# A change to a kernel

A Trainium2 kernel in raw Bass. Each change is traced through the code before it is run; then its result is given, and at the end why.

## The inputs

From the reference program:

~~~python
D_MODEL = 1024
BATCH = 1
SEQ = 256
DEPTH = 2
DEC_BATCH = 8
DEC_SEQ = 16
PAST_LEN = 512
CHUNK = 64
N_A_LAYERS = DEPTH // 2
N_B_LAYERS = DEPTH - N_A_LAYERS
RWKV_HEAD = 64
RWKV_HEADS = D_MODEL // RWKV_HEAD
DECAY_LORA = 64
AAA_LORA = 64
GATE_LORA = 128
GN_EPS = 64e-5
DIFF_HEADS = 8
DIFF_DH = D_MODEL // (2 * DIFF_HEADS)
ROT_DIM = DIFF_DH // 4
ROPE_THETA = 500000.0
Q_BLOCK = 128
SUBLN_EPS = 1e-5
PEER_HEADS = 8
PEER_KEYS = 128
PEER_EXPERTS = PEER_KEYS * PEER_KEYS
PEER_DKEY = 256
PEER_DHALF = PEER_DKEY // 2
PEER_TOPK = 16
PEER_ROWS = 64
DN_ALPHA = (2.0 * DEPTH) ** 0.25
DN_BETA = (8.0 * DEPTH) ** -0.25
LN_EPS = 1e-5
kernel_name = "yoco_rwkv7_diffattn_peer_stream_step"
F32 = jnp.float32
~~~

The reference program's inputs, by name, type and shape:

~~~text
x_prompt: float32 [1, 256, 1024]
x_sample: float32 [8, 16, 1024]
state_wkv: float32 [1, 8, 16, 64, 64]
state_shift: float32 [1, 8, 1, 1024]
cache_k: float32 [8, 512, 8, 2, 64]
cache_v: float32 [8, 512, 8, 128]
rwkv_mu: float32 [1, 6, 1024]
rwkv_w_rkv: float32 [1, 3, 1024, 1024]
rwkv_w0: float32 [1, 1024]
rwkv_w1: float32 [1, 1024, 64]
rwkv_w2: float32 [1, 64, 1024]
rwkv_a0: float32 [1, 1024]
rwkv_a1: float32 [1, 1024, 64]
rwkv_a2: float32 [1, 64, 1024]
rwkv_g1: float32 [1, 1024, 128]
rwkv_g2: float32 [1, 128, 1024]
rwkv_k_k: float32 [1, 1024]
rwkv_k_a: float32 [1, 1024]
rwkv_r_k: float32 [1, 16, 64]
rwkv_lnx_g: float32 [1, 1024]
rwkv_lnx_b: float32 [1, 1024]
rwkv_w_out: float32 [1, 1024, 1024]
w_kv: float32 [1024, 2048]
diff_w_q: float32 [1, 1024, 1024]
diff_lambda: float32 [1, 4, 64]
diff_subln_g: float32 [1, 128]
diff_w_o: float32 [1, 1024, 1024]
ln_mix_g: float32 [2, 1024]
ln_mix_b: float32 [2, 1024]
ln_ffn_g: float32 [2, 1024]
ln_ffn_b: float32 [2, 1024]
peer_w_query: float32 [2, 1024, 2048]
peer_sub_keys: float32 [2, 2, 128, 128]
peer_u: float32 [2, 16384, 1024]
peer_v: float32 [2, 16384, 1024]
~~~

## The kernel

This version passes the check below. Parts that the changes do not touch are left out, as marked.

~~~python
import math
from contextlib import ExitStack, contextmanager
import numpy as np
import concourse.bass as bass
from concourse import mybir
F32 = mybir.dt.float32
U32 = mybir.dt.uint32
I32 = mybir.dt.int32
ALU = mybir.AluOpType
ACT = mybir.ActivationFunctionType
AX = mybir.AxisListType
P = 128
D = 1024
KD = D // P
# ... lines 15 to 18 left out
TOK = TILES * P
L = 16
NCH = P // L
H, N = 16, 64
# ... lines 23 to 36 left out
    at, where = 0, {}
# ... lines 38 to 75 left out
    def by(self, n=1):
        self.made += n
        return self.sem, n
    def at(self, n):
        return self.sem, self.base + n
# ... lines 81 to 89 left out
    def sig(self, name):
        if name not in self.signals:
            self.signals[name] = Signal(self.ctx, self.nc, name)
        return self.signals[name]
# ... lines 94 to 105 left out
    before = [s.made for s in counted]
# ... lines 107 to 126 left out
class Operands:
    NAMES = ("a", "r", "B", "k", "v", "e_end", "B_end", "K_end")
    def __init__(self, core, ctx, name, parts, side="left"):
        self.core = core
# ... lines 131 to 142 left out
    def at(self, name, cols):
        part, first = divmod(cols.start, HALF)
        return self.tile[:, part, self.NAMES.index(name), first:first + cols.stop - cols.start]
def rwkv_operands(core, io):
# ... lines 147 to 149 left out
    with ExitStack() as ctx:
# ... lines 151 to 158 left out
        xT, dxT = sb("xT", [P, KD, TOK + DEC_BATCH]), sb("dxT", [P, KD, TOK])
        mixed = sb("mixed", [P, 2, KD, TOK])
# ... lines 161 to 163 left out
        hidden = sb("hidden", [P, TOK])
# ... lines 165 to 186 left out
        with nc.Block(no_gpsimd_drain=True) as block:
# ... lines 188 to 242 left out
            def _(pe):
# ... lines 244 to 246 left out
                def lora(m):
# ... lines 248 to 250 left out
                    out = aux[0:n, "wag".index(m) % 2, 0:TOK]
# ... lines 252 to 300 left out
                for i in range(KD):
# ... lines 302 to 305 left out
                    pe.transpose(aux[:, i % 2, TOK:TOK + DEC_BATCH], shift_rows[:, i * P:(i + 1) * P],
# ... lines 307 to 328 left out
            def _(act):
# ... lines 330 to 332 left out
                def inner(m, f):
# ... lines 334 to 337 left out
                    act.activation(hidden[0:n, :], aux[0:n, i % 2, 0:TOK], f).then_inc(*hid_done.by())
# ... lines 339 to 355 left out
                for i in range(KD):
                    act.wait_ge(*xT_psum.at(i + 1))
                    act.copy(xT[:, i, :], aux[:, i % 2, 0:TOK + DEC_BATCH]).then_inc(*xT_done.by())
# ... lines 359 to 396 left out
            def _(dve):
                own = in_order(dve, dve_steps)
                s_cur = xT[:, :, SEQ:TOK].rearrange("p k (b s) -> p k b s", s=DEC_SEQ)
                s_dx = dxT[:, :, SEQ:TOK].rearrange("p k (b s) -> p k b s", s=DEC_SEQ)
                wide = lambda x: x.unsqueeze(2).broadcast_to([P, H, N])
                def mix(m):
# ... lines 403 to 405 left out
                    for i in range(KD):
                        c = PLAN[j][1] * KD + i
                        ins = dve.scalar_tensor_tensor(mixed[:, j % 2, i, :], dxT[:, i, :], mu_cols[:, c:c + 1], xT[:, i, 0:TOK], ALU.mult, ALU.add)
# ... lines 409 to 466 left out
                own(dve.tensor_tensor(s_dx[:, :, :, 0], xT[:, :, TOK:], s_cur[:, :, :, 0], ALU.subtract))
# ... lines 468 to 489 left out
def wkv_chunks(core, ops, w, t):
# ... lines 491 to 495 left out
    with ExitStack() as ctx:
# ... lines 497 to 521 left out
        with nc.Block(no_gpsimd_drain=True) as block:
# ... lines 523 to 527 left out
            def _(pe):
# ... lines 529 to 556 left out
                def squares(g, out, left, right):
                    for h in range(GH):
                        mm = pe.matmul(bank[out][:, h * P:(h + 1) * P], left[:, h], right[:, h])
# ... lines 560 to 612 left out
                for g in range(NG + 1):
                    front, b = g < NG, g - 1
                    back = b >= 0
                    if front:
                        features(g)
                    if back:
# ... lines 619 to 622 left out
                    if back:
# ... lines 624 to 626 left out
                    if back:
# ... lines 628 to 630 left out
                    if back:
# ... lines 632 to 634 left out
                    if back:
# ... lines 636 to 638 left out
                    if back:
# ... lines 640 to 642 left out
                    if back:
# ... lines 644 to 646 left out
                    if back:
                        state_terms(b, 1)
            @block.scalar
            def _(act):
# ... lines 651 to 656 left out
                for g in range(NG + 1):
                    front, b = g < NG, g - 1
                    back = b >= 0
# ... lines 660 to 674 left out
                    if back:
# ... lines 676 to 680 left out
                    if back:
# ... lines 682 to 684 left out
                    if back:
                        terms(b, 1)
            @block.vector
            def _(dve):
# ... lines 689 to 711 left out
                for g in range(NG + 1):
                    front, b = g < NG, g - 1
                    back = b >= 0
                    if back:
# ... lines 716 to 721 left out
                    if back:
# ... lines 723 to 725 left out
                    if back:
# ... lines 727 to 731 left out
                    if back:
# ... lines 733 to 773 left out
def wkv_states(core, io, w, t, beside):
# ... lines 775 to 778 left out
    PAIRS, PH2 = H // 2, H // 4
    half = lambda r: slice(r * N, (r + 1) * N)
    with ExitStack() as ctx:
        Yt = ctx.enter_context(nc.sbuf_tensor(f"Yt_{t}", [P, PAIRS, P], F32))
# ... lines 783 to 787 left out
        before = lambda c, q: start[:, q // PH2, c, q % PH2, :] if sample else G[:, c, q, :]
# ... lines 789 to 963 left out
def layer_norm_roots(core, act, mv, rstd, tiles=range(TILES)):
# ... lines 965 to 967 left out
def project_and_norm(core, io, actT, weight, layer, name, tiles):
    nc = core.nc
    with ExitStack() as ctx:
# ... lines 971 to 980 left out
        with nc.Block(no_gpsimd_drain=True) as block:
            @block.sync
            def _(sp):
                for k in range(KD // 2):
                    sp.dma_start(wt[:, 2 * k:2 * k + 2, :], weight[k]).then_inc(*pn_w[k].by(16))
# ... lines 986 to 1032 left out
                dve.wait_ge(*lam_exp.at(1))
                own(dve.tensor_tensor(neg_lam[:], dot[:, 1:2], dot[:, 0:1], ALU.subtract))
                own(dve.tensor_scalar(neg_lam[:], neg_lam[:], -LAM_INIT, None, ALU.add))
        core.end_stage()
def top16(dve, steps, passed, values, places, source):
    own = in_order(dve, steps)
    dve.sem_inc(*passed.by())
    for v, s in zip(values, source):
        ins = dve.max(v[:, 0:8], s)
    own(ins)
    dve.sem_inc(*passed.by())
    for v, p, s in zip(values, places, source):
        dve.max_index(p[:, 0:8], v[:, 0:8], s)
    for v, s in zip(values, source):
        ins = dve.match_replace(s, v[:, 0:8], s, -3.0e38)
    own(ins)
    dve.sem_inc(*passed.by())
    for v, s in zip(values, source):
        ins = dve.max(v[:, 8:16], s)
    own(ins)
    dve.sem_inc(*passed.by())
    for v, p, s in zip(values, places, source):
        ins = dve.max_index(p[:, 8:16], v[:, 8:16], s)
    own(ins)
class Picks:
    HC = 2 * PH
    GROUP = 4
    def __init__(self, core, ctx, scores, layer):
        def sb(name, shape, dt=F32):
            return ctx.enter_context(core.nc.sbuf_tensor(f"pk_{name}_{layer}", shape, dt))
        HC = self.HC
        self.core, self.scores = core, scores
        self.best, self.best_at = sb("best", [P, TILES, HC, PTOP]), sb("best_at", [P, TILES, HC, PTOP], U32)
        self.best_at_f = sb("best_at_f", [P, HC, PTOP])
        self.top, self.top_at = sb("top", [P, PH, PTOP]), sb("top_at", [P, PH, PTOP], U32)
        self.found, self.gate, self.norm = sb("found", [P, 2, SLOTS]), sb("gate", [P, SLOTS]), sb("norm", [P, PH])
        self.gates = self.gate[:].rearrange("p (h k) -> p h k", k=PTOP)
        self.steps, self.passed = core.sig("choose_steps"), core.sig("passed")
        self.gate_arg, self.gate_exp, self.picked, self.turned = (core.sig(n) for n in ("gate_arg", "gate_exp", "picked", "turned"))
    def best_of(self, dve, t, group):
        heads = range(group * self.GROUP, (group + 1) * self.GROUP)
        top16(dve, self.steps, self.passed, [self.best[:, t, m, :] for m in heads],
              [self.best_at[:, t, m, :] for m in heads], [self.scores[:, t, m, :] for m in heads])
    def choose(self, dve, t):
        core, own = self.core, in_order(dve, self.steps)
        best, best_at, best_at_f, top, top_at, found = self.best[:, t], self.best_at[:, t], self.best_at_f, self.top, self.top_at, self.found
        digit, digit_f = (x.rearrange("p (c m) k -> p c (m k)", c=2) for x in (best_at, best))
        cand = self.scores[:, t].rearrange("p (h c) k -> p h (c k)", c=2)
        heads4 = [P, PH, PTOP, PTOP]
        two = best.rearrange("p (h c) k -> p h c k", c=2)
        dve.tensor_copy(best_at_f[:], best_at)
        own(dve.tensor_tensor(cand.rearrange("p h (i j) -> p h i j", j=PTOP), two[:, :, 0, :].unsqueeze(3).broadcast_to(heads4),
                              two[:, :, 1, :].unsqueeze(2).broadcast_to(heads4), ALU.add))
        top16(dve, self.steps, self.passed, [top[:, h, :] for h in range(PH)], [top_at[:, h, :] for h in range(PH)], [cand[:, h, :] for h in range(PH)])
        flat = top_at[:].rearrange("p h k -> p (h k)")
        dve.tensor_scalar(digit[:, 0, :], flat, 4, None, ALU.logical_shift_right)
        own(dve.tensor_scalar(digit[:, 1, :], flat, 15, None, ALU.bitwise_and))
        if t > 0:
            dve.wait_ge(*self.turned.at(t))
        own(dve.tensor_tensor(self.gates, top[:], top[:, :, 0:1].broadcast_to([P, PH, PTOP]), ALU.subtract))
        dve.sem_inc(*self.gate_arg.by())
        own(dve.tensor_copy(digit_f, digit))
        two_at = best_at_f[:].rearrange("p (h c) k -> p h c k", c=2)
        hot = cand.rearrange("p h (k j) -> p (h k) j", j=PTOP)
        hot4 = hot.rearrange("p (h k) j -> p h k j", k=PTOP)
        for c in range(2):
            own(dve.tensor_tensor(hot, core.const("iota").unsqueeze(1).broadcast_to([P, SLOTS, PTOP]),
                                  digit_f[:, c, :].unsqueeze(2).broadcast_to([P, SLOTS, PTOP]), ALU.is_equal))
            own(dve.tensor_tensor(hot4, hot4, two_at[:, :, c, :].unsqueeze(2).broadcast_to(heads4), ALU.mult))
            own(dve.tensor_reduce(found[:, c, :], hot, AX.X, ALU.add))
        dve.wait_ge(*self.gate_exp.at(t + 1))
        own(dve.tensor_reduce(self.norm[:], self.gates, AX.X, ALU.add))
        own(dve.reciprocal(self.norm[:], self.norm[:]))
        own(dve.tensor_tensor(self.gates, self.gates, self.norm[:].unsqueeze(2).broadcast_to([P, PH, PTOP]), ALU.mult))
        dve.sem_inc(*self.picked.by())
    def exponent(self, act, t):
        act.wait_ge(*self.gate_arg.at(t + 1))
        act.activation(self.gate[:], self.gate[:], ACT.Exp).then_inc(*self.gate_exp.by())
def experts(core, io, layer, xT):
    nc = core.nc
# ... lines 1113 to 1125 stand in the diff
        ring = sb("ring", [P, PLACES, 2 * D])
        area = sb("scores", [P, TILES * HC * PK])
        scores = area[:].rearrange("p (t m k) -> p t m k", t=TILES, m=HC)
        picks_in = area[:].rearrange("p (b q x) -> p b q x", b=2, q=QUARTERS)
        staging = sb("staging", [P, 2 * PK * QUARTER])
        picks_out = staging[:].rearrange("p (b i w) -> p b i w", b=2, i=PK)
        qT = staging[:, 0:8 * TOK].rearrange("p (m t) -> p m t", m=8)
        g, b, res = (staging[:, i * D:(i + 1) * D] for i in range(3))
        weight = sb("weight", [P, W_PLACES, CHUNK, TOK])
        keysT = sb("keysT", [P, 2, P])
        hot_a, hot_b = sb("hot_a", [P, 2, FOUR, P]), sb("hot_b", [P, 2, FOUR, P])
        slots = sb("slots", [P, 2, 3, P])
        stats, mv, rstd = sb("stats", [P, 2, 6]), sb("mv", [P, 2]), sb("rstd", [P, 1])
        acc = ctx.enter_context(nc.psum_tensor(f"ex_acc_{layer}", [P, 2 * TILES, HALF], F32))
        work = ctx.enter_context(nc.psum_tensor(f"ex_work_{layer}", [P, 2, HALF], F32))
        picks = Picks(core, ctx, scores, layer)
        came = [core.sig(f"loaded{i}") for i in range(PLACES)]
        keys_in, vec_in = core.sig("keys_in"), core.sig("vectors_in")
        q_psum, q_done, s_psum, s_done = core.sig("rows_psum"), core.sig("rows_copied"), core.sig("s_psum"), core.sig("ps_done")
        d_psum, d_done, v_psum, weighed = core.sig("dots_psum"), core.sig("dots_done"), core.sig("rows_summed"), core.sig("weighed")
# ... lines 1146 to 1164 stand in the diff
            freed.append(q_psum.at(2 * i + 2))
        U_PIECE, V_PIECE = {}, {}
        def expect_u(pair):
            U_PIECE[pair] = len(pieces)
            pieces.append(io["expert_u"][layer, pair])
            freed.append(d_psum.at(2 * pair + 2))
        def expect_v(at, pair):
            V_PIECE[at] = len(pieces)
            pieces.append(io["expert_v"][layer, pair])
            freed.append(v_psum.at(2 * at + 2))
        PAIRS = CHUNK // 2
        for pair in range(EARLY * PAIRS):
            expect_u(pair)
        for n in range(CHUNKS):
# ... lines 1179 to 1185 stand in the diff
        def sets_ahead(block):
            return [SETS * t + PER_BLOCK * (block - s) + i for t, s in enumerate(START) if s <= block < s + SETS // PER_BLOCK for i in range(PER_BLOCK)]
        with nc.Block(no_gpsimd_drain=True) as block:
            @block.sync
            def _(sp):
                loaded = [0]
                def load(upto):
                    for n in range(loaded[0], upto):
                        if n >= PLACES:
# ... lines 1195 to 1220 stand in the diff
                picks_of(1)
                for n in range(CHUNKS):
# ... lines 1223 to 1230 stand in the diff
                    for t in range(TILES):
                        sp.wait_ge(*normed.at(t + 1))
                        sp.dma_start(row_tile(io["y_prompt"], io["y_sample"], t), core.x_tok[:, t, :]).then_inc(*core.sig("stored").by(16))
                    sp.wait_ge(*core.sig("stored").at(16 * TILES))
            @block.tensor
            def _(pe):
                def key_products(q):
                    pe.wait_ge(*q_done.at(4 * q + 4))
                    if q == 0:
                        pe.wait_ge(*keys_in.at(16))
                    for t in range(TILES):
                        n = TILES * q + t
                        if n >= 6:
                            pe.wait_ge(*s_done.at(n - 5))
                        for m in range(4 * q, 4 * q + 4):
                            mm = pe.matmul(acc[:, n % 6, (m % 4) * P:(m % 4 + 1) * P], qT[:, m % 8, t * P:(t + 1) * P], keysT[:, m % 2, :])
                        mm.then_inc(*s_psum.by())
                def dots(i):
                    if i % 2 == 0:
                        pe.wait_ge(*ready(U_PIECE[i // 2]))
                    if i >= 2:
                        pe.wait_ge(*d_done.at(i - 1))
                    else:
                        pe.wait_ge(*q_done.at(HC))
                    u = tile(U_PIECE[i // 2]).rearrange("p (b k e) -> p b k e", b=2, k=KD)[:, i % 2]
                    for k in range(KD):
                        mm = pe.matmul(work[:, i % 2, 0:TOK], u[:, k, :], xT[:, k, :], start=(k == 0), stop=(k == KD - 1))
                    mm.then_inc(*d_psum.by())
                def turn_slots(t):
                    pe.wait_ge(*picks.picked.at(t + 1))
                    if t > 0:
                        pe.wait_ge(*turn_done.at(t))
                    for i, src in enumerate((picks.found[:, 0, :], picks.found[:, 1, :], picks.gate[:])):
                        mm = pe.transpose(acc[:, 0, i * P:(i + 1) * P], src, ident)
                    mm.then_inc(*picks.turned.by())
                def spread(n):
                    pe.wait_ge(*a_hot.at(n + 1))
                    pe.wait_ge(*b_hot.at(n + 1))
                    if n >= 5:
                        pe.wait_ge(*p_done.at(n - 4))
                    for i in range(FOUR):
                        mm = pe.matmul(acc[:, 1 + n % 5, i * P:(i + 1) * P], hot_a[:, n % 2, i, :], hot_b[:, n % 2, i, :])
                    mm.then_inc(*p_psum.by())
                def rows(n, i):
                    at = n * CHUNK + i
                    if i % 2 == 0:
                        pe.wait_ge(*ready(V_PIECE[at // 2]))
                    pe.wait_ge(*weighed.at(at + 1))
                    v = tile(V_PIECE[at // 2])[:, i % 2 * D:(i % 2 + 1) * D]
                    for t in range(TILES):
                        for h in range(2):
                            mm = pe.matmul(acc[:, 2 * t + h, :], weight[:, place(n), i, t * P:(t + 1) * P], v[:, h * HALF:(h + 1) * HALF],
                                           start=(at == 0), stop=(at == CHUNK * CHUNKS - 1))
                    mm.then_inc(*v_psum.by())
                for m in range(HC):
                    if m % 2 == 0:
                        pe.wait_ge(*ready(m // 2))
                    if m >= 2:
                        pe.wait_ge(*q_done.at(m - 1))
                    w = tile(m // 2).rearrange("p (k n) -> p k n", k=KD)
                    for k in range(KD):
                        mm = pe.matmul(work[:, m % 2, 0:TOK], w[:, k, (m % 2) * P:(m % 2 + 1) * P], xT[:, k, :], start=(k == 0), stop=(k == KD - 1))
                    mm.then_inc(*q_psum.by())
                    if m % 4 == 0 and m > 0:
                        key_products(m // 4 - 1)
                key_products(HC // 4 - 1)
                for i in range(EARLY * CHUNK):
                    if i + 2 in START:
                        turn_slots(START.index(i + 2))
                    for n in sets_ahead(i):
                        spread(n)
                    dots(i)
                pe.wait_ge(*p_done.at(SETS * TILES))
                for n in range(CHUNKS):
                    for i in range(CHUNK):
                        if EARLY + n < CHUNKS:
                            dots((EARLY + n) * CHUNK + i)
                        rows(n, i)
            @block.scalar
            def _(act):
                def copy_scores(q):
                    for t in range(TILES):
                        n = TILES * q + t
                        act.wait_ge(*s_psum.at(n + 1))
                        act.copy(scores[:, t, 4 * q:4 * q + 4, :].rearrange("p m k -> p (m k)"), acc[:, n % 6, :]).then_inc(*s_done.by())
# ... lines 1316 to 1325 stand in the diff
                    act.wait_ge(*picks.turned.at(t + 1))
                    if t >= 2:
                        act.wait_ge(*a_hot.at(SETS * (t - 1)))
                        act.wait_ge(*b_hot.at(SETS * (t - 1)))
                    act.copy(slots[:, t % 2].rearrange("p i w -> p (i w)"), acc[:, 0, 0:3 * P]).then_inc(*turn_done.by())
                def keep(n):
                    quarter, at = divmod(n, QUARTER // FOUR)
                    buf = quarter % 2
                    if at == 0 and quarter >= 2:
                        act.wait_ge(*p_out[buf].at(16 * (quarter // 2)))
                    act.wait_ge(*p_psum.at(n + 1))
                    act.copy(picks_out[:, buf, :, FOUR * at:FOUR * (at + 1)].rearrange("p i w -> p w i"),
                             acc[:, 1 + n % 5, :].rearrange("p (w i) -> p w i", w=FOUR)).then_inc(*p_done.by())
                    if at == QUARTER // FOUR - 1:
                        act.wait_ge(*p_done.at(n + 1))
                        act.dma_start(core.picks[quarter], picks_out[:, buf].rearrange("p i w -> p (i w)")).then_inc(*p_out[buf].by(16))
                for m in range(HC):
                    act.wait_ge(*q_psum.at(m + 1))
                    if m >= 8 and m % 4 == 0:
                        act.wait_ge(*s_psum.at(TILES * (m // 4 - 1)))
                    act.copy(qT[:, m % 8, :], work[:, m % 2, 0:TOK]).then_inc(*q_done.by())
                    if m % 4 == 0 and m > 0:
                        copy_scores(m // 4 - 1)
                copy_scores(HC // 4 - 1)
                for i in range(EARLY * CHUNK):
                    if i + 3 in START:
                        picks.exponent(act, START.index(i + 3))
                    if i + 2 in START:
                        copy_slots(START.index(i + 2))
                    for n in sets_ahead(i):
                        keep(n)
                    gelu(i)
                for i in range(EARLY * CHUNK, CHUNKS * CHUNK):
                    gelu(i)
                layer_norm_roots(core, act, mv, rstd)
            @block.vector
            def _(dve):
                own = in_order(dve, dve_steps)
                for q in range(HC // 4):
                    for t in range(TILES):
                        dve.wait_ge(*s_done.at(TILES * q + t + 1))
                        picks.best_of(dve, t, q)
                keys = core.const("keys_iota")
                for t in range(TILES):
                    picks.choose(dve, t)
                    dve.wait_ge(*turn_done.at(t + 1))
                    first, gate = slots[:, t % 2, 0], slots[:, t % 2, 2]
                    for n in range(SETS * t, SETS * (t + 1)):
                        if n >= 2:
                            dve.wait_ge(*p_psum.at(n - 1))
                        for i in range(FOUR):
                            w = n % SETS * FOUR + i
                            ins = dve.tensor_scalar(hot_b[:, n % 2, i, :], keys, first[:, w:w + 1], gate[:, w:w + 1], ALU.is_equal, ALU.mult)
# ... lines 1379 to 1389 stand in the diff
                dve.wait_ge(*v_psum.at(CHUNK * CHUNKS))
                for t in range(TILES):
                    x = core.x_tok[:, t, :]
                    own(dve.scalar_tensor_tensor(res, x, ALPHA, acc[:, 2 * t:2 * t + 2, :].rearrange("p h n -> p (h n)"), ALU.mult, ALU.add))
                    layer_norm_steps(core, dve, own, res, x, g, b, stats, mv, rstd, t + 1)
                    dve.sem_inc(*normed.by())
            @block.gpsimd
            def _(pool):
                keys = core.const("keys_iota")
                for t in range(TILES):
                    pool.wait_ge(*turn_done.at(t + 1))
                    second = slots[:, t % 2, 1]
                    for n in range(SETS * t, SETS * (t + 1)):
                        if n >= 2:
                            pool.wait_ge(*p_psum.at(n - 1))
                        for i in range(FOUR):
                            w = n % SETS * FOUR + i
                            ins = pool.tensor_scalar(hot_a[:, n % 2, i, :], keys, second[:, w:w + 1], None, ALU.is_equal)
                        ins.then_inc(*a_hot.by())
        core.end_stage()
def attention_projections(core, io, xT, tok):
    nc = core.nc
    names = "kvq"
    with ExitStack() as ctx:
        def sb(name, shape, dt=F32):
            return ctx.enter_context(nc.sbuf_tensor(f"ap_{name}", shape, dt))
        PLACES = 6
        ring = sb("ring", [P, PLACES, 2 * D])
        rot = sb("rot", [P, 4, 2 * DH, ROT // 2])
        acc = ctx.enter_context(nc.psum_tensor("ap_acc", [P, 2 * TILES, HALF], F32))
        came = [core.sig(f"loaded{i}") for i in range(PLACES)]
        w_used, full, free, dve_steps = core.sig("w_used"), core.sig("acc_full"), core.sig("acc_free_act"), core.sig("dve_steps")
        turned, stored = core.sig("rotated"), core.sig("kv_out")
        PAIRS = KD // 2
        def store(sp, i, t):
            n = names[i]
            tail = "h c d -> (b s) (h c d)" if n == "k" else "h e -> (b s) (h e)"
            rows = io[f"cache_{n}_{'p' if t < 2 else 's'}"].rearrange("b s " + tail)
            sp.dma_start(rows[t * P:(t + 1) * P, :] if t < 2 else rows, tok[n][:, t, :]).then_inc(*stored.by(16))
        with nc.Block(no_gpsimd_drain=True) as block:
            @block.sync
            def _(sp):
                for n in range(3 * PAIRS):
                    if n >= PLACES:
                        sp.wait_ge(*w_used.at(n - PLACES + 1))
                    sp.dma_start(ring[:, n % PLACES], io["kvq_by_pair"][n].rearrange("p a b -> p (a b)")).then_inc(*came[n % PLACES].by(16))
                for t in range(TILES):
                    sp.wait_ge(*turned.at(t + 1))
                    store(sp, 0, t)
                    sp.wait_ge(*free.at(2 * (TILES + t) + 2))
                    store(sp, 1, t)
                sp.wait_ge(*stored.at(16 * 2 * TILES))
            @block.tensor
            def _(pe):
                for i in range(3):
                    for t in range(TILES):
                        for k in range(KD):
                            n = i * PAIRS + k // 2
                            if t == 0 and k % 2 == 0:
                                pe.wait_ge(*came[n % PLACES].at(16 * (n // PLACES + 1)))
                            for h in range(2):
                                if k == 0 and i > 0:
                                    pe.wait_ge(*free.at(2 * TILES * (i - 1) + 2 * t + h + 1))
                                mm = pe.matmul(acc[:, 2 * t + h, :], xT[:, k, t * P:(t + 1) * P], ring[:, n % PLACES, k % 2 * D + h * HALF:k % 2 * D + (h + 1) * HALF],
                                               start=(k == 0), stop=(k == KD - 1))
                                if k == KD - 1:
                                    mm.then_inc(*full.by())
                            if t == TILES - 1 and k % 2 == 1 and k < KD - 1:
                                mm.then_inc(*w_used.by())
                    pe.wait_ge(*full.at(2 * TILES * (i + 1)))
                    pe.sem_inc(*w_used.by())
            @block.scalar
            def _(act):
                for i in range(3):
                    for t in range(TILES):
                        for h in range(2):
                            act.wait_ge(*full.at(2 * (TILES * i + t) + h + 1))
                            act.copy(tok[names[i]][:, t, h * HALF:(h + 1) * HALF], acc[:, 2 * t + h, :]).then_inc(*free.by())
            @block.vector
            def _(dve):
# ... lines 1470 to 1582 left out
def sample_attention(core, io, qT, kT, v_tok, oT, neg_lam):
# ... lines 1584 to 1591 left out
    with ExitStack() as ctx:
# ... lines 1593 to 1595 left out
        order = [("k", 0), ("k", 1)]
        for b in range(1, DEC_BATCH):
            order += [("k", 2 * b), ("k", 2 * b + 1), ("v", 2 * b - 2), ("v", 2 * b - 1)]
        order += [("v", 2 * DEC_BATCH - 2), ("v", 2 * DEC_BATCH - 1)]
        place = {key: n for n, key in enumerate(order)}
        came = [core.sig(f"loaded{i}") for i in range(PLACES)]
        piece = lambda n, i: ring[:, place[n, i] % PLACES].rearrange("p (j e) -> p j e", e=HALF)
        ready = lambda n, i: came[place[n, i] % PLACES].at(16 * (place[n, i] // PLACES + 1))
# ... lines 1604 to 1618 left out
        with nc.Block(no_gpsimd_drain=True) as block:
            @block.sync
            def _(sp):
                for j, (n, i) in enumerate(order):
                    if j >= PLACES:
                        sp.wait_ge(*freed(*order[j - PLACES]))
# ... lines 1625 to 1766 left out
        core.end_stage()
def head_norm(core, io, oT):
    nc = core.nc
    flat = oT[:].rearrange("p h t -> p (h t)")
    PARTS = DH * TOK // HALF
    with ExitStack() as ctx:
        def sb(name, shape, dt=F32):
            return ctx.enter_context(nc.sbuf_tensor(f"hn_{name}", shape, dt))
        sq, ones, gain = sb("sq", [P, PARTS, HALF]), sb("ones", [P, P]), sb("gain", [P, 1])
        bank = [ctx.enter_context(nc.psum_tensor(f"hn_b{i}", [P, HALF], F32)) for i in range(PARTS)]
        hn_in, hn_sq, hn_sum, hn_inv, hn_root = (core.sig(n) for n in ("vectors_in", "squares", "rows_psum", "inverses", "rows_copied"))
        dve_steps = core.sig("dve_steps")
        cols = [slice(i * HALF, (i + 1) * HALF) for i in range(PARTS)]
        with nc.Block(no_gpsimd_drain=True) as block:
            @block.sync
            def _(sp):
                sp.dma_start(gain[:], io["diff_subln_g"].rearrange("a (p e) -> (a p) e", e=1)).then_inc(*hn_in.by(16))
            @block.tensor
            def _(pe):
                for i in range(PARTS):
                    pe.wait_ge(*hn_sq.at(i + 1))
                    pe.matmul(bank[i][:], ones[:], sq[:, i, :]).then_inc(*hn_sum.by())
            @block.scalar
            def _(act):
                for i in range(PARTS):
                    act.wait_ge(*hn_inv.at(i + 1))
                    act.activation(sq[:, i, :], sq[:, i, :], ACT.Sqrt).then_inc(*hn_root.by())
            @block.vector
            def _(dve):
                own = in_order(dve, dve_steps)
                own(dve.memset(ones[:], 1.0))
                for i in range(PARTS):
                    dve.tensor_tensor(sq[:, i, :], flat[:, cols[i]], flat[:, cols[i]], ALU.mult).then_inc(*hn_sq.by())
                dve.wait_ge(*hn_in.at(16))
                own(dve.tensor_scalar(gain[:], gain[:], 1.0 - LAM_INIT, None, ALU.mult))
                for i in range(PARTS):
                    dve.wait_ge(*hn_sum.at(i + 1))
                    own(dve.tensor_scalar(sq[:, i, :], bank[i][:], 1.0 / P, SUBLN_EPS, ALU.mult, ALU.add))
                    own(dve.reciprocal(sq[:, i, :], sq[:, i, :]))
                    dve.sem_inc(*hn_inv.by())
                for i in range(PARTS):
                    dve.wait_ge(*hn_root.at(i + 1))
                    own(dve.scalar_tensor_tensor(flat[:, cols[i]], flat[:, cols[i]], gain[:, 0:1], sq[:, i, :], ALU.mult, ALU.mult))
        core.end_stage()
def attention(core, io, neg_lam):
    nc = core.nc
    with ExitStack() as ctx:
        def sb(name, shape):
            return ctx.enter_context(nc.sbuf_tensor(f"at_{name}", shape, F32))
        oT, v_tok = sb("oT", [P, DH, TOK]), sb("v_tok", [P, TILES, D])
        with ExitStack() as turned:
            kT, qT = (turned.enter_context(nc.sbuf_tensor(f"at_{n}T", [P, DH, TOK], F32)) for n in "kq")
            with ExitStack() as plain:
                xT = plain.enter_context(nc.sbuf_tensor("at_xT", [P, KD, TOK], F32))
                tok = {n: plain.enter_context(nc.sbuf_tensor(f"at_tok_{n}", [P, TILES, D], F32)) for n in "kq"}
                tok["v"] = v_tok
                to_features(core, core.x_tok, xT, "at_x", TILES)
                attention_projections(core, io, xT, tok)
                to_features(core, tok["k"], kT, "at_k", TILES)
                to_features(core, tok["q"], qT, "at_q", TILES)
            for t in range(TILES - 1):
                prompt_attention(core, t, qT, kT, v_tok, oT, neg_lam)
            sample_attention(core, io, qT[:, :, SEQ:], kT[:, :, SEQ:], v_tok[:, TILES - 1, :], oT[:, :, SEQ:], neg_lam)
        head_norm(core, io, oT)
        project_and_norm(core, io, oT, io["out_by_pair"], 1, "diff", TILES)
INS = ["x_prompt", "x_sample", "state_shift",
       "rwkv_mu", "rwkv_w_rkv", "rwkv_w0", "rwkv_w1", "rwkv_w2", "rwkv_a0", "rwkv_a1", "rwkv_a2",
       "rwkv_g1", "rwkv_g2", "rwkv_k_k", "rwkv_k_a", "rwkv_r_k", "rwkv_lnx_g", "rwkv_lnx_b",
       "diff_lambda", "diff_subln_g",
       "ln_mix_g", "ln_mix_b", "ln_ffn_g", "ln_ffn_b"]
OUTS = {"y_prompt": (1, SEQ, D), "y_sample": (DEC_BATCH, DEC_SEQ, D),
        "wkv_p": (2, P, H // 4 * N), "shift_p": (1, 1, 1, D),
        "cache_k_p": (1, SEQ, DH, 2, DD), "cache_v_p": (1, SEQ, DH, 2 * DD),
        "wkv_s": (2, P, NCH * H // 4 * N), "shift_s": (1, DEC_BATCH, 1, D),
        "cache_k_s": (DEC_BATCH, DEC_SEQ, DH, 2, DD), "cache_v_s": (DEC_BATCH, DEC_SEQ, DH, 2 * DD)}
def program(nc, io, stages=99):
    with ExitStack() as ctx:
        core = Core(nc, ctx)
        core.where, width = constant_layout()
        core.constants = ctx.enter_context(nc.sbuf_tensor("constants_sb", [P, width], F32))
# ... lines 1847 to 1853 stand in the diff
        with ExitStack() as rwkv:
            gated = rwkv.enter_context(nc.sbuf_tensor("gated_wkv", [P, TILES, D], F32))
            time_mixing(core, io, gated)
            mixT = rwkv.enter_context(nc.sbuf_tensor("mixT", [P, KD, TOK], F32))
            to_features(core, gated, mixT, "rwkv", TILES)
            project_and_norm(core, io, mixT, io["mix_by_pair"], 0, "rwkv", TILES)
        mixing_weight(core, io, neg_lam)
        for layer in range(2):
            if layer == 1:
                attention(core, io, neg_lam)
            with ExitStack() as mixer:
                xT = mixer.enter_context(nc.sbuf_tensor(f"ex_xT_{layer}", [P, KD, TOK], F32))
                to_features(core, core.x_tok, xT, f"ex_{layer}", TILES)
                experts(core, io, layer, xT)
def kernel(**inputs):
    import concourse.bacc as bacc
    from concourse.bass_utils import run_bass_kernel_spmd
    nc = bacc.Bacc("TRN2", target_bir_lowering=False, num_devices=1)
    arrays, io = {}, {}
    def put(name, a):
        arrays[f"in_{name}"] = np.ascontiguousarray(a)
        io[name] = nc.dram_tensor(f"in_{name}", a.shape, F32, kind="ExternalInput").ap()
    for name in INS:
        put(name, np.asarray(inputs[name]))
    past = np.asarray(inputs["cache_k"]).reshape(DEC_BATCH, PAST, 2, 4, P).transpose(0, 2, 4, 3, 1)
    put("past_k", past)
    past = np.asarray(inputs["cache_v"]).reshape(DEC_BATCH, PAST // P, P, 2, HALF).transpose(0, 3, 2, 1, 4)
    put("past_v", past)
    by_pair = lambda w: w.reshape(-1, 2, P, D).transpose(0, 2, 1, 3)
    w_kv = np.asarray(inputs["w_kv"])
    put("kvq_by_pair", by_pair(np.concatenate([w_kv[:, 0:D], w_kv[:, D:], np.asarray(inputs["diff_w_q"])[0]], 0)))
    put("mix_by_pair", by_pair(np.asarray(inputs["rwkv_w_out"])[0]))
    states = np.asarray(inputs["state_wkv"]).reshape(DEC_BATCH, 2, H // 4, 2, N, N)
    put("states_turned", states.transpose(1, 3, 5, 0, 2, 4).reshape(2, P, -1))
    put("out_by_pair", by_pair(np.asarray(inputs["diff_w_o"])[0]))
    put("query_by_head", np.asarray(inputs["peer_w_query"]).reshape(2, KD, P, PH, 2 * P).transpose(0, 3, 2, 1, 4))
    put("keys_turned", np.asarray(inputs["peer_sub_keys"]).transpose(0, 3, 1, 2))
    pairs = PK // 2
    put("expert_u", np.asarray(inputs["peer_u"]).reshape(2, pairs, 2, P, KD, P).transpose(0, 1, 5, 2, 4, 3).reshape(2, pairs, P, 2 * D))
    put("expert_v", np.asarray(inputs["peer_v"]).reshape(2, pairs, 2, P, D).transpose(0, 1, 3, 2, 4).reshape(2, pairs, P, 2 * D))
    put("constants", shape_constants())
    for name, shape in OUTS.items():
        io[name] = nc.dram_tensor(f"out_{name}", shape, F32, kind="ExternalOutput").ap()
    program(nc, io)
    r = run_bass_kernel_spmd(nc, [arrays], core_ids=[0])
    out = {name: r.results[0][f"out_{name}"] for name in OUTS}
    for name, b in (("wkv_p", 1), ("wkv_s", DEC_BATCH)):
        out[name] = np.asarray(out[name]).reshape(2, 2, N, b, H // 4, N).transpose(3, 0, 4, 1, 5, 2).reshape(1, b, H, N, N)
    return tuple(out[name] for name in OUTS)
~~~

## The check

Each version is built for the chip and then run in the instruction-level simulator with its race detector on. The run must end, and the outputs must be finite and agree with the reference within bounds. A version can fail by a data race, a semaphore race, a deadlock, NaN or inf, wrong values, a read of memory that it has not written, or a refusal by the build. The simulator fills memory that was never written with NaN and refuses most reads of bytes that still belong to an earlier tile. The race detector takes semaphore waits and drains, with what follows from them, as order. Queue order serves between TensorE's matmuls and transposes, except in the row-tile case below; on another engine it does not order a compute instruction's write after an earlier compute instruction's read, whatever the distance. It also counts as data races, when nothing orders them, two engines on one PSUM bank and 32-partition quadrant, reads included; two matmuls from different row tiles of one tiling mode into one bank and quadrant; and two Pool instructions in which different Q7 cores both read or both write the same 16 partitions, the cores being counted from each operand's start partition. A wait on an engine's compute instruction covers its earlier compute instructions. Most reads of SBUF or PSUM bytes last written under another tensor's name are refused, padding included.

## Change 1, to the kernel above

~~~diff
--- before.py
+++ after.py
@@ -1113,13 +1113,12 @@
     ident = core.const("ident")
     HC = 2 * PH
     CHUNK, CHUNKS = 8, EXPERTS // P // 8
-    EARLY, SPILLED, W_PLACES = 10, 6, 5
+    EARLY, W_PLACES = 4, 5
     PLACES = 4
     QUARTER, FOUR = 32, 4
     QUARTERS = TOK // QUARTER
-    SETS, PER_BLOCK = P // FOUR, 4
-    START = (28, 46, 64)
-    order = list(range(SPILLED, CHUNKS)) + list(range(SPILLED))
+    SETS, PER_BLOCK = P // FOUR, 8
+    START = (14, 21, 28)
     with ExitStack() as ctx:
         def sb(name, shape, dt=F32):
             return ctx.enter_context(nc.sbuf_tensor(f"ex_{name}_{layer}", shape, dt))
@@ -1146,19 +1145,9 @@
         turn_done, a_hot, b_hot = core.sig("turn_done"), core.sig("a_hot"), core.sig("b_hot")
         p_psum, p_done = core.sig("picks_psum"), core.sig("picks_done")
         p_out, p_in = [core.sig(f"picks_out{i}") for i in range(2)], [core.sig(f"picks_in{i}") for i in range(2)]
-        w_moved = [core.sig(f"weights_moved{i}") for i in range(W_PLACES)]
         dve_steps, normed = core.sig("dve_steps"), core.sig("normed")
         core.sig("ln_var"), core.sig("ln_rstd")
-        place = lambda n: (n + SPILLED) % W_PLACES
-        moves = [0] * W_PLACES
-        left, back = {}, {}
-        for c in range(SPILLED):
-            moves[c % W_PLACES] += 1
-            left[c] = w_moved[c % W_PLACES].at(16 * moves[c % W_PLACES])
-        for r in range(SPILLED):
-            p = (CHUNKS + r) % W_PLACES
-            moves[p] += 1
-            back[r] = w_moved[p].at(16 * moves[p])
+        place = lambda n: n % W_PLACES
         pieces, freed = [], []
         for i in range(PH):
             pieces.append(io["query_by_head"][layer, i].rearrange("p a b -> p (a b)"))
@@ -1179,7 +1168,7 @@
             for j in range(PAIRS):
                 if EARLY + n < CHUNKS:
                     expect_u((EARLY + n) * PAIRS + j)
-                expect_v(n * PAIRS + j, order[n] * PAIRS + j)
+                expect_v(n * PAIRS + j, n * PAIRS + j)
         tile = lambda n: ring[:, n % PLACES]
         ready = lambda n: came[n % PLACES].at(16 * (n // PLACES + 1))
         first_v = V_PIECE[0] - 1
@@ -1195,26 +1184,16 @@
                             sp.wait_ge(*freed[n - PLACES])
                         sp.dma_start(tile(n), pieces[n]).then_inc(*came[n % PLACES].by(16))
                     loaded[0] = upto
-                def spill(c):
-                    sp.wait_ge(*d_done.at(CHUNK * (c + 1)))
-                    sp.dma_start(core.spilled_weights[c], weight[:, c % W_PLACES]).then_inc(*w_moved[c % W_PLACES].by(16))
-                def reload(r):
-                    sp.wait_ge(*left[r])
-                    sp.wait_ge(*v_psum.at(CHUNK * (CHUNKS + r - W_PLACES - SPILLED + 1)))
-                    p = (CHUNKS + r) % W_PLACES
-                    sp.dma_start(weight[:, p], core.spilled_weights[r]).then_inc(*w_moved[p].by(16))
                 def picks_of(n):
                     if n >= 2:
                         sp.wait_ge(*weighed.at(CHUNK * (n - 1)))
-                    c = order[n]
+                    c = n
                     sp.dma_start(picks_in[:, n % 2], core.picks[:, :, c * CHUNK * QUARTER:(c + 1) * CHUNK * QUARTER].rearrange("q j x -> j q x")).then_inc(*p_in[n % 2].by(16))
                 load(PLACES)
                 sp.dma_start(keysT[:], io["keys_turned"][layer]).then_inc(*keys_in.by(16))
                 load(PH)
                 for c in range(EARLY):
                     load(PH + PAIRS * (c + 1))
-                    if 1 <= c <= SPILLED:
-                        spill(c - 1)
                 sp.wait_ge(*p_out[0].at(16 * QUARTERS // 2))
                 sp.wait_ge(*p_out[1].at(16 * QUARTERS // 2))
                 picks_of(0)
@@ -1223,8 +1202,6 @@
                     load(V_PIECE[PAIRS * n + PAIRS - 1] + 1)
                     if n + 2 < CHUNKS:
                         picks_of(n + 2)
-                    if 6 <= n < 6 + SPILLED:
-                        reload(n - 6)
                 sp.dma_start(g, io["ln_ffn_g"][layer:layer + 1, :].broadcast_to([P, D])).then_inc(*vec_in.by(16))
                 sp.dma_start(b, io["ln_ffn_b"][layer:layer + 1, :].broadcast_to([P, D])).then_inc(*vec_in.by(16))
                 if layer == 1:
@@ -1316,10 +1293,7 @@
                 def gelu(i):
                     c = i // CHUNK
                     if c >= W_PLACES and i % CHUNK == 0:
-                        if c - W_PLACES < SPILLED:
-                            act.wait_ge(*left[c - W_PLACES])
-                        else:
-                            act.wait_ge(*v_psum.at(CHUNK * (c - W_PLACES - SPILLED + 1)))
+                        act.wait_ge(*v_psum.at(CHUNK * (c - W_PLACES + 1)))
                     act.wait_ge(*d_psum.at(i + 1))
                     act.activation(weight[:, c % W_PLACES, i % CHUNK, :], work[:, i % 2, 0:TOK], ACT.Gelu).then_inc(*d_done.by())
                 def copy_slots(t):
@@ -1379,11 +1353,8 @@
                         ins.then_inc(*b_hot.by())
                 for n in range(CHUNKS):
                     dve.wait_ge(*p_in[n % 2].at(16 * (n // 2 + 1)))
-                    if order[n] < SPILLED:
-                        dve.wait_ge(*back[order[n]])
                     for i in range(CHUNK):
-                        if order[n] >= SPILLED:
-                            dve.wait_ge(*d_done.at(order[n] * CHUNK + i + 1))
+                        dve.wait_ge(*d_done.at(n * CHUNK + i + 1))
                         w = weight[:, place(n), i, :].rearrange("p (q x) -> p q x", q=QUARTERS)
                         dve.tensor_tensor(w, w, picks_in[:, n % 2, :, i * QUARTER:(i + 1) * QUARTER], ALU.mult).then_inc(*weighed.by())
                 dve.wait_ge(*vec_in.at(32))
@@ -1847,7 +1818,6 @@
         core.operands = nc.dram_tensor("operands", [TILES, P, 2, len(Operands.NAMES), HALF], F32, kind="Internal").ap()
         core.gates = nc.dram_tensor("gates", [TILES, P, 2, 2, HALF], F32, kind="Internal").ap()
         core.picks = nc.dram_tensor("picks", [12, P, PK * 32], F32, kind="Internal").ap()
-        core.spilled_weights = nc.dram_tensor("spilled_weights", [6, P, 8, TOK], F32, kind="Internal").ap()
         rwkv_operands(core, io)
         core.x_tok = ctx.enter_context(nc.sbuf_tensor("x_tok", [P, TILES, D], F32))
         neg_lam = ctx.enter_context(nc.sbuf_tensor("neg_lam", [P, 1], F32))
~~~

### Trace

1. The hunks in order.
   - Constants: `EARLY` 10→4, `SPILLED` and `order` removed, `PER_BLOCK` 4→8, `START` (28,46,64)→(14,21,28). `W_PLACES` stays 5.
   - Signals: `w_moved`, `moves`, `left`, `back` removed; `place(n)` becomes `n % W_PLACES`.
   - Piece plan: `expect_v` takes pair `n * PAIRS + j` in natural order.
   - Sync queue: `spill` and `reload` removed; `picks_of` uses `c = n`.
   - Sync loop: the `reload` call removed.
   - ScalarE `gelu`: the place is freed by `v_psum.at(CHUNK * (c - W_PLACES + 1))`.
   - VectorE: waits for `back` removed; `d_done.at(n * CHUNK + i + 1)` always waited on.
   - `program`: the DRAM tensor `spilled_weights` removed.

2. Removed names. The printed body of `experts`, together with the diff, is complete. `rows` uses `place(n)`, `V_PIECE`, `weight` and `weighed`; `sets_ahead` uses `SETS`, `PER_BLOCK` and `START`. No use of `order`, `SPILLED`, `left`, `back`, `w_moved` or `core.spilled_weights` remains in it. The `order` in `sample_attention` is its own local. `first_v` is computed but unused. Closed.

3. Does the new schedule spread every set? `EARLY * CHUNK` = 32 blocks and `SETS // PER_BLOCK` = 4. Tile 0 uses blocks 14–17 (sets 0–31), tile 1 blocks 21–24 (32–63), tile 2 blocks 28–31 (64–95). `i + 3 in START` gives exponents at 11, 18, 25; `i + 2 in START` gives turns and slot copies at 12, 19, 26. The last set falls in block 31, inside `range(32)`, so `p_done.at(96)` can be met. At 16 sets per former four blocks nothing else depended on the old block count.

4. Can the early phase lock?
   - At i=11 ScalarE waits for `gate_arg.at(1)`, raised by `choose(0)`, which needs only `s_done` from `copy_scores`, issued earlier. It then runs `gelu(11)`. TensorE at i=12 waits for `picked.at(1)`, needing `gate_exp.at(1)`, already produced. ScalarE `copy_slots(0)` at i=12 follows `gelu(11)`, whose `d_psum.at(12)` came from `dots(11)`, issued before the turn.
   - At i=14 TensorE issues spreads 0–7 before `dots(14)`; spread 5 needs `p_done.at(1)`. ScalarE reaches `keep(0)` after `gelu(13)`, and `dots(13)` is already issued. Spread 7 needs `p_done.at(3)`, also from that block. No later dots stand in the way.
   - VectorE and Pool build set n after `p_psum.at(n - 1)`, the release of that hot buffer by spread n-2. Spreads proceed one set at a time without a cycle.
   - At i=18 `exponent(1)` needs `choose(1)` to reach `gate_arg`, hence hot sets 0–31, hence `p_psum.at(30)`, all from spreads through block 17. `turned.at(1)` came at i=12. The turn at 19 follows. At i=25 the same holds with sets 32–63 and `p_psum.at(62)`, issued by block 24.

5. Buffers touched sooner. Turning writes bank 0, spreads write banks 1–5. Could ScalarE still be reading a score bank? `picked.at(1)` follows every `s_done`, since `best_of` waits for all of them before `choose(0)`. Spread 0 follows `a_hot.at(1)`, after `turn_done.at(1)`, so it is ordered too. `copy_slots(2)` rewrites `slots[:, 0]`; it waits for `a_hot.at(32)` and `b_hot.at(32)`. `picks_out` aliases `qT`; the first `keep` follows key products through `s_done` and `picked`. Closed.

6. The `picks_out` halves. 32 / 4 = 8 sets make a quarter, now exactly one block. Quarter 2 at n=16 waits for `p_out[0].at(16)`, issued by ScalarE itself at n=7. Six transfers per half give 96; sync waits for `16 * QUARTERS // 2` = 96 on each. The Trainium skill's DMA page says that only the full 16 per transfer means the data landed; here each half's next transfer is issued after the previous full count was waited on, and the sync wait is for the final total, so no partial counts can mix.

7. Can sync starve TensorE? Query pieces are 0–7, early expert pieces 8–23. The loads for c=0..3 reach 24 before the `p_out` wait, so `dots(0)` to `dots(31)` have all their weights and the spreads finish. `picks_of(0)` then overwrites `area`: all readers of scores precede the spreads, hence precede `p_out`. Its size is 2·12·256 = 6144 elements, equal to 3·16·128.

8. The ring after the early phase.
   - n=0: piece 24 is u pair 16, 25 is v pair 0, alternating to 31. Piece 24 needs `freed[20]` = `d_psum.at(26)`, already due. Piece 28 needs `d_psum.at(34)`, from `dots(33)`, and is used by `dots(36)`. Piece 29 needs `v_psum.at(2)` and is used by `rows(0,4)`. Piece 31 needs `v_psum.at(4)`, used at `rows(0,6)`.
   - The last release there needs `weighed.at(4)`, which needs picks 0; `picks_of(0)` and `picks_of(1)` were issued before the loop. Later `picks_of(n + 2)` waits for `weighed.at(8*(n + 1))`, which needs picks n and gelu of chunk n, finished or supplied by already loaded pieces.
   - At n=11 the last u pieces, pairs 60–63, are consumed. From n=12 only v pieces follow; each refers to the piece four earlier, already used by a preceding dot or row. The final v pair is 63, and `rows(15,7)` reads its second half. Each `came` increment follows the release of its place, so its waits stay separate.

9. Weight places. Chunks 0–3 fill places 0–3 early; chunk 4 fills place 4 during n=0. Is place 0 overwritten while in use? `gelu(40)` waits for `v_psum.at(8)`; `rows(0,7)` is issued before `dots(40)`. TensorE then issues `dots(40)`, `rows(1,0)`, `dots(41)`; `dots(42)` needs `d_done.at(41)`, available once row 0's chunk ended. A middle chunk, c=9, uses place 4 after `v_psum.at(40)`, all rows through chunk 4. Chunk 15 uses place 0 after `v_psum.at(88)`, rows through chunk 10. `rows` itself waits for `weighed`, so the older VectorE multiply is covered as well. No cycle and no race.

10. The multiply. For n=0, VectorE waits for `d_done.at(i + 1)` and reads place 0; for n=7 it waits for `d_done.at(57 + i)` and reads place 2, where gelu of chunk 7 wrote. Those dots run at n=3, long before rows of n=7. `picks_in[:, n % 2]` is rewritten only after `weighed.at(8*(n - 1))`, which covers chunk n-2. The `p_in` count 16·(n//2+1) reaches 128 at n=14 and 15. Picks, gelu weights and v pair all use chunk n, so the product pairs the same experts.

11. PSUM at the handover. `p_done.at(96)` precedes the first rows into all six `acc` banks; ScalarE's slot copies precede those completions. Each bank has its own sum, started at `at == 0` and ended at 127. The Trainium skill's PSUM page says that a first matmul clears written-bits over its bank and quadrants; no other sum shares a bank, and `dots` stays in the two `work` banks under `d_done`. Final norms wait for `v_psum.at(128)`. Closed.

12. Space only falls: no SBUF or PSUM tile grows and an internal DRAM tensor disappears. No new operand kind appears. The riskiest access is gelu of chunk 5 reusing place 0; `v_psum.at(8)`, issued before `dots(40)`, closes it. The forecast is a pass, with remaining doubt in the parts left out.

Verdict before the run: it passes the check (chance of passing: 94 in 100).

### Result

The version passed the check. It also gave the right result on a Trainium2 chip.

## Why change 1 passed

A near version deadlocked:

~~~text
DeadlockException: Deadlock detected!
simulate(): machine quiescent with 54 timeline(s) still parked — deadlock:
  core 0 I-10393: parked on SemWait { wait: SyncWait { sync_type: semaphore, id: 207, ant_name: Some("picks_psum"), wait_mode: sem_ge_imm, wait_value: Some(14), wait_reg: None }, receive_overhead_ns: 35 }
  core 0 I-5009: parked on SemWait { wait: SyncWait { sync_type: semaphore, id: 200, ant_name: Some("dots_psum"), wait_mode: sem_ge_imm, wait_value: Some(22), wait_reg: None }, receive_overhead_ns: 0 }
[cut]
~~~

From that version to this one:

~~~diff
--- before.py
+++ after.py
@@ -1119,5 +1119,5 @@
     QUARTERS = TOK // QUARTER
     SETS, PER_BLOCK = P // FOUR, 8
-    START = (20, 24, 28)
+    START = (14, 21, 28)
     with ExitStack() as ctx:
         def sb(name, shape, dt=F32):
~~~

The tightest place is the spacing of `START`. ScalarE runs `picks.exponent` three blocks before a tile's start, ahead of that block's `keep` calls. For tile 1 it waits for `gate_arg`, which VectorE raises in `choose(1)` only after hot sets 0–31, so after `p_psum.at(30)`. Spread 29 produces that count and needs `p_done.at(25)`, from `keep(24)` in the tile's fourth block. The exponent must therefore come at least four blocks after the previous start, a gap of at least seven. `START = (14, 21, 28)` gives exactly seven twice: the exponent at block 18 follows blocks 14–17.

The near version had `START = (20, 24, 28)`. Its second exponent stood at block 21, when only sets 0–7 had been kept. Spreads could reach set 12; spread 13 needs `p_done.at(9)`, behind the exponent. So `picks_psum` stopped at 13, while set 15's hot build waits for 14, as the message shows. `dots(21)` stood behind spread 13, so `dots_psum` stopped at 21. The parked wait for 22 is likely sync's release of a u piece, `d_psum.at(2 * pair + 2)` with pair 10. The rule comes from the code's in-order queues and waits; the message confirms the counts.

The trace in hindsight. The forecast was right. Step 4 decided it: exponents at 11, 18 and 25, with `p_psum.at(30)` and `p_psum.at(62)` supplied by blocks 17 and 24, is the check that the near version fails.

Step 7 is false where it says "all readers of scores precede the spreads": `choose(1)` and `choose(2)` read `scores` after sets 0–31 and 0–63 are under way. Each precedes only the sets of its own tile and of later ones; the total of 96 on each `p_out` still orders them before `picks_of(0)`.

The pass settles the doubt over the left-out parts as far as this check goes.

To carry over. When a schedule of early blocks is compressed, check for each pair of starts that a wait placed ahead of the next start comes after every `keep` that its producer needs; here that takes a gap of seven blocks.
